# A change to a kernel

A Trainium2 kernel in Tile. Each change is traced through the code before it is run; then its result is given, and at the end why.

## The inputs

From the reference program:

~~~python
D_MODEL = 1024
BATCH = 1
SEQ = 1024
DEPTH = 1
N_META = 16
HEAD_DIM = 64
MIX_WIDTH = D_MODEL
W_A = MIX_WIDTH // 2
W_B = MIX_WIDTH - W_A
N_HEADS_A = W_A // HEAD_DIM
N_HEADS_B = W_B // HEAD_DIM
CONV_A_WIDTH = 3
CONV_B_WIDTH = 31
IN_PROJ_WIDTH = 3 * W_A + 2 * W_B
D_FF = ((8 * D_MODEL // 3 + 255) // 256) * 256
RMS_EPS = 1e-6
LN_EPS = 1e-5
kernel_name = "hybrid_shortconv_conformer_block"
_drawn_inputs = setup_inputs
def setup_inputs(seed: int = 0) -> dict:
    key = jax.random.key(seed)
    ks = jax.random.split(key, 20)
    f32 = jnp.float32
    def nrm(k, shape, scale):
        return jax.random.normal(k, shape, f32) * scale
    def gain(k, n):
        return jnp.ones((DEPTH, n), f32) + 0.05 * jax.random.normal(k, (DEPTH, n), f32)
    return {
        "x": jax.random.normal(ks[0], (BATCH, SEQ, D_MODEL), f32),
        "meta_tokens": nrm(ks[1], (N_META, D_MODEL), 1.0),
        "pre_mix_norm": gain(ks[2], D_MODEL),
        "w_in": nrm(ks[3], (DEPTH, D_MODEL, IN_PROJ_WIDTH), D_MODEL ** -0.5),
        "conv_a_w": nrm(ks[4], (DEPTH, CONV_A_WIDTH, W_A), CONV_A_WIDTH ** -0.5),
        "conv_b_w": nrm(ks[5], (DEPTH, CONV_B_WIDTH, W_B), CONV_B_WIDTH ** -0.5),
        "conv_b_bias": nrm(ks[6], (DEPTH, W_B), 0.02),
        "ln_b_gain": gain(ks[7], W_B),
        "ln_b_bias": nrm(ks[8], (DEPTH, W_B), 0.02),
        "w_out": nrm(ks[9], (DEPTH, MIX_WIDTH, D_MODEL), MIX_WIDTH ** -0.5),
        "post_mix_norm": gain(ks[10], D_MODEL),
        "pre_ffn_norm": gain(ks[11], D_MODEL),
        "w_gate": nrm(ks[12], (DEPTH, D_MODEL, D_FF), D_MODEL ** -0.5),
        "w_up": nrm(ks[13], (DEPTH, D_MODEL, D_FF), D_MODEL ** -0.5),
        "w_down": nrm(ks[14], (DEPTH, D_FF, D_MODEL), D_FF ** -0.5),
        "post_ffn_norm": gain(ks[15], D_MODEL),
    }
def setup_inputs(seed=0):
    import zlib
    import numpy as np
    out = dict(_drawn_inputs(seed))
    spreads = {}
    factors = {'conv_b_bias': 3.372, 'ln_b_bias': 6.503}
    for name, (base, spread) in spreads.items():
        noise = np.random.default_rng([zlib.crc32(name.encode()), seed]).standard_normal(out[name].shape)
        drawn = base * np.exp(spread * noise) if base else spread * noise
        out[name] = __import__('jax').numpy.asarray(drawn.astype(out[name].dtype))
    for name, factor in factors.items():
        out[name] = (out[name] * factor).astype(out[name].dtype)
    return out
~~~

## The kernel

This version passes the check below.

~~~python
from contextlib import ExitStack
import concourse.bass as bass
import concourse.tile as tile
from concourse import mybir
from concourse.masks import make_identity
from concourse._compat import with_exitstack
F32 = mybir.dt.float32
F32R = mybir.dt.float32r
I32 = mybir.dt.int32
AF = mybir.ActivationFunctionType
ALU = mybir.AluOpType
PSUM = bass.MemoryType.PSUM
P = 128
D = 1024
SEQ = 1024
META = 16
PAD = 4
TT = PAD + META + SEQ
T3 = TT // 3
CA = 3
CB = 31
TC = SEQ + CA - 1
C3 = TC // 3
G0 = CB - 1 - META - PAD
DFF = 2816
KD = D // P
NF = DFF // P
NP = NF // 2
HALF = SEQ // 2
RMS_EPS = 1e-6
LN_EPS = 1e-5
MAGIC = 1597463007.0
RSCALE = -1.0 / 8192.0
LOW = 2000
HEAD = (1, 6, 7, 7)
O_MIX = 0
O_CA = O_MIX + KD
O_CB = O_CA + 4 * CA
O_CBB = O_CB + 4 * CB
O_LG = O_CBB + 4
O_LB = O_LG + 4
NPAR = O_LB + 4
@with_exitstack
def hybrid_block(ctx: ExitStack, tc: tile.TileContext, xT, x, w_in, w_out, w_gate, w_up, w_down, par, g_post, g_ffn, g_out, out):
    nc = tc.nc
    const = ctx.enter_context(tc.tile_pool(name="const", bufs=1))
    dram = ctx.enter_context(tc.tile_pool(name="dram", bufs=1, space=bass.MemoryType.DRAM))
    wp = ctx.enter_context(tc.tile_pool(name="wp", bufs=3))
    xg = ctx.enter_context(tc.tile_pool(name="xg", bufs=8))
    sm = ctx.enter_context(tc.tile_pool(name="sm", bufs=2))
    tp = ctx.enter_context(tc.tile_pool(name="tp", bufs=5))
    pa = ExitStack()
    aux = pa.enter_context(tc.tile_pool(name="aux", bufs=2, space=PSUM))
    ident = const.tile([P, P], F32, name="ident")
    make_identity(nc, ident)
    pw = aux.tile([P, 512], F32, tag="a", name="warm")
    for i in range(12):
        nc.tensor.matmul(pw[:, :P], ident, ident, start=True, stop=True)
    ones = const.tile([P, P], F32, name="ones")
    nc.vector.memset(ones, 1.0 / 512.0)
    pr = const.tile([P, NPAR], F32, name="pr")
    def big(name, dt=F32R, pool=None):
        return (pool or xg).tile([P, 2 * TT if pool is None else 4 * HALF], dt, tag="x", name=name)
    def blocks(t):
        return t[:, : 4 * HALF].rearrange("p (a b) -> p a b", a=4)
    def load_unit(src, name):
        ws = wp.tile([P, D], F32, tag="ws", name=f"ws_{name}", bufs=3)
        nc.sync.dma_start(ws, src)
        return ws
    def split_unit(ws, name, eng=None):
        wh = wp.tile([P, D], F32R, tag="wh", name=f"wh_{name}")
        wl = wp.tile([P, D], F32R, tag="wl", name=f"wl_{name}")
        nc.scalar.copy(wh, ws)
        (eng or nc.gpsimd).tensor_tensor(wl, ws, wh.bitcast(F32), op=ALU.subtract)
        return wh, wl
    def unit(src, name, eng=None):
        return split_unit(load_unit(src, name), name, eng)
    def mm3(o, lh, ll, rh, rl, start, stop, again=False):
        nc.tensor.matmul(o, lh, rh, start=start, stop=False, skip_group_check=again)
        nc.tensor.matmul(o, lh, rl, start=False, stop=False, skip_group_check=again)
        nc.tensor.matmul(o, ll, rh, start=False, stop=stop, skip_group_check=again)
    def rsqrt_n(ss, inv_n, eps, n, name, more=None):
        v = sm.tile([P, 16], F32, tag="v", name=f"v_{name}")
        b = sm.tile([P, 16], I32, tag="b", name=f"b_{name}")
        s = sm.tile([P, 16], F32, tag="s", name=f"s_{name}")
        t = sm.tile([P, 16], F32, tag="tt", name=f"t_{name}")
        v, b, s, t = v[:, :n], b[:, :n], s[:, :n], t[:, :n]
        nc.vector.tensor_scalar(v, ss, inv_n, eps, op0=ALU.mult, op1=ALU.add)
        if more is not None:
            nc.vector.tensor_scalar(v, more, inv_n, v, op0=ALU.mult, op1=ALU.add)
        nc.vector.tensor_scalar(b, v.bitcast(I32), 1, None, op0=ALU.logical_shift_right)
        nc.vector.tensor_scalar(s.bitcast(I32), b, -1.0, MAGIC, op0=ALU.mult, op1=ALU.add)
        for k in (3.0, 12.0, 768.0):
            if n == 1:
                nc.vector.tensor_scalar(t, s, v, s, op0=ALU.mult, op1=ALU.mult)
            else:
                nc.vector.tensor_tensor(t, s, s, op=ALU.mult)
                nc.vector.tensor_tensor(t, t, v, op=ALU.mult)
            nc.vector.scalar_tensor_tensor(s, t, k, s, op0=ALU.subtract, op1=ALU.mult)
        return s
    p1 = ExitStack()
    ya = ExitStack()
    yap = ya.enter_context(tc.tile_pool(name="yap", bufs=8, side="right"))
    gp = p1.enter_context(tc.tile_pool(name="gp", bufs=4))
    ct = p1.enter_context(tc.tile_pool(name="ct", bufs=2))
    ps1 = p1.enter_context(tc.tile_pool(name="ps1", bufs=2, space=PSUM))
    def units_in(m):
        return w_in[m]
    M_B, M_C, M_H, M_V, M_G = 0, 4, 8, 12, 16
    nc.scalar.dma_start(pr, par)
    xhb = [big(f"xh{j}").rearrange("p (a b) -> p a b", a=2) for j in range(4)]
    xlb = [big(f"xl{j}").rearrange("p (a b) -> p a b", a=2) for j in range(4)]
    for t in xhb + xlb:
        nc.gpsimd.memset(t[:, :, :PAD].bitcast(F32), 0.0)
    xh = [xhb[k // 2][:, k % 2, :] for k in range(KD)]
    xl = [xlb[k // 2][:, k % 2, :] for k in range(KD)]
    def load_x(k):
        t = tp.tile([P, TT], F32, tag="t", name=f"xs{k}")[:, PAD:]
        nc.sync.dma_start(t, xT[k])
        return t
    w0 = {}
    for n in ("g0", "v0"):
        w0[n] = [wp.tile([P, D], dt, tag=tag, name=f"{tag}_in_{n}", bufs=3) for dt, tag in ((F32, "ws"), (F32R, "wh"), (F32R, "wl"))]
    def load_w0(n, m, c):
        nc.sync.dma_start(w0[n][0][:, c], units_in(m)[:, c])
    def split_w0(n, c):
        ws, wh, wl = w0[n]
        nc.scalar.copy(wh[:, c], ws[:, c])
        nc.vector.tensor_tensor(wl[:, c], ws[:, c], wh[:, c].bitcast(F32), op=ALU.subtract)
    sa = [gp.tile([P, G0 + TT], F32, tag="g", name=f"sa{j}")[:, G0 + PAD :] for j in range(2)]
    def split_x(k):
        h, l, t = xh[k][:, PAD:], xl[k][:, PAD:], xs[k]
        g = pr[:, O_MIX + k : O_MIX + k + 1]
        nc.scalar.activation(h, t, AF.Copy, scale=g)
        nc.vector.scalar_tensor_tensor(l, t, g, h.bitcast(F32), op0=ALU.mult, op1=ALU.subtract)
    def square_x(k):
        t = xs[k]
        if k < 2:
            nc.scalar.activation(sa[k], t, AF.Square)
        else:
            nc.scalar.activation(t, t, AF.Square)
            j = int(k in (3, 5))
            (nc.vector, nc.gpsimd)[j].tensor_tensor(sa[j], sa[j], t, op=ALU.add)
    xs = {}
    cut = [slice(0, 2 * P), slice(2 * P, D)]
    for j in range(2):
        load_w0("g0", M_G, cut[j])
        xs[j] = load_x(j)
        load_w0("v0", M_V, cut[j])
    for k in range(2, KD):
        xs[k] = load_x(k)
    for j in range(2):
        split_w0("g0", cut[j])
        split_x(j)
        split_w0("v0", cut[j])
    for k in range(KD):
        if k >= 2:
            split_x(k)
        square_x(k)
    wg0, wv0 = w0["g0"][1:], w0["v0"][1:]
    pg0 = ps1.tile([P, 3, 512], F32, tag="p", name="p_g0")
    pv0 = ps1.tile([P, 3, 512], F32, tag="p", name="p_v0")
    def mm_k(p, w, k, t0, n, parts):
        ks = slice(k * P, (k + 1) * P)
        for j in range(parts):
            ts_ = slice(t0 + j * n, t0 + (j + 1) * n)
            mm3(p[:, j, :n], w[0][:, ks], w[1][:, ks], xh[k][:, ts_], xl[k][:, ts_], k == 0, k == KD - 1)
    for k in range(KD):
        mm_k(pg0, wg0, k, 0, T3, 3)
        mm_k(pv0, wv0, k, 0, T3, 3)
    NT = SEQ // P
    ss = aux.tile([P, 512], F32, tag="a", name="ss_x")
    nc.vector.tensor_tensor(sa[0], sa[0], sa[1], op=ALU.add)
    for i in range(NT + 1):
        c = slice(META + i * P, META + (i + 1) * P) if i < NT else slice(0, META)
        nc.tensor.matmul(ss[: c.stop - c.start, i : i + 1], sa[0][:, c], ones[:, :1], start=True, stop=True)
    sx = sm.tile([P, 16], F32, tag="sx", name="sx")
    nc.gpsimd.memset(sx, 1.0)
    nc.vector.tensor_copy(sx[:, :NT], ss[:, :NT])
    nc.vector.tensor_copy(sx[:META, NT : NT + 1], ss[:META, NT : NT + 1])
    rx = rsqrt_n(sx[:, : NT + 1], 512.0 / D, RMS_EPS, NT + 1, "x")
    rB = gp.tile([P, TT], F32, tag="rB", name="rB", bufs=1)
    nc.gpsimd.memset(rB[:, :PAD], 0.0)
    for i0, i1 in ((NT, NT + 1), (0, 4), (4, 8)):
        pb = aux.tile([P, 512], F32, tag="a", name=f"pb_x{i0}")
        for i in range(i0, i1):
            n = P if i < NT else META
            nc.tensor.transpose(pb[:, (i - i0) * P : (i - i0) * P + n], rx[:n, i : i + 1].broadcast_to([n, P]), ident[:n, :n])
        n = META if i0 == NT else 512
        o = PAD if i0 == NT else PAD + META + i0 * P
        nc.scalar.activation(rB[:, o : o + n], pb[:, :n], AF.Copy, scale=RSCALE)
    r2 = gp.tile([P, TT], F32, tag="r2", name="r2", bufs=1)
    nc.gpsimd.tensor_tensor(r2, rB, rB, op=ALU.mult)
    rB3 = rB.rearrange("p (a b) -> p a b", a=3)
    gpad = []
    def glu(a, pgt, pvt, first):
        sg = tp.tile([P, TT], F32, tag="t", name=f"sg{a}")
        sg3 = sg.rearrange("p (a b) -> p a b", a=3)
        if first:
            nc.scalar.copy(sg3, pgt[:, :, :T3])
            vs = tp.tile([P, TT], F32, tag="t", name=f"vs{a}")
            nc.scalar.copy(vs.rearrange("p (a b) -> p a b", a=3), pvt()[:, :, :T3])
            nc.vector.tensor_tensor(sg, sg, rB, op=ALU.mult)
        else:
            nc.vector.tensor_tensor(sg3, pgt[:, :, :T3], rB3, op=ALU.mult)
        nc.scalar.activation(sg, sg, AF.Sigmoid)
        nc.gpsimd.tensor_tensor(sg, sg, rB, op=ALU.mult)
        gt = gp.tile([P, G0 + TT], F32, tag="g", name=f"g{a}")
        nc.gpsimd.memset(gt[:, :G0], 0.0)
        if first:
            nc.vector.tensor_tensor(gt[:, G0:], vs, sg, op=ALU.mult)
        else:
            nc.vector.tensor_tensor(gt[:, G0:].rearrange("p (a b) -> p a b", a=3), pvt()[:, :, :T3], sg3, op=ALU.mult)
        gpad.append(gt)
    z = [gp.tile([P, SEQ], F32, tag="z", name=f"z{a}") for a in range(4)]
    wb = lambda a, j: pr[:, O_CB + a * CB + j : O_CB + a * CB + j + 1]
    def conv_head(a):
        nc.scalar.activation(z[a], gpad[a][:, 0:SEQ], AF.Identity, scale=wb(a, 0), bias=pr[:, O_CBB + a : O_CBB + a + 1])
        for j in range(1, HEAD[a]):
            t = ct.tile([P, SEQ], F32, tag="ct", name=f"ct{a}{j}")
            nc.scalar.activation(t, gpad[a][:, j : j + SEQ], AF.Copy, scale=wb(a, j))
            nc.gpsimd.tensor_tensor(z[a], z[a], t, op=ALU.add)
    def conv_tail(pieces, psum=True):
        if psum:
            acc = [aux.tile([P, 512], F32, tag="a", name=f"acc{a}{hf}") for a, hf in pieces]
        else:
            acc = [z[a][:, hf * HALF : (hf + 1) * HALF] for a, hf in pieces]
        first = min(HEAD[a] for a, hf in pieces)
        for j in range(first, CB):
            for (a, hf), p in zip(pieces, acc):
                if j < HEAD[a]:
                    continue
                o = z[a][:, hf * HALF : (hf + 1) * HALF]
                s = gpad[a][:, hf * HALF + j : hf * HALF + j + HALF]
                nc.vector.scalar_tensor_tensor(o if j == CB - 1 else p, s, wb(a, j), o if j == HEAD[a] else p, op0=ALU.mult, op1=ALU.add)
    yh, yl = [None] * 8, [None] * 8
    yb = {}
    def chunk_sum(t, src):
        nc.vector.tensor_tensor(t, src(0), src(1), op=ALU.add)
        nc.vector.tensor_tensor(t, t, src(2), op=ALU.add)
        nc.vector.tensor_tensor(t, t, src(3), op=ALU.add)
        return t
    def spread(col, name):
        pb = aux.tile([P, 512], F32, tag="a", name=f"pb_{name}")
        for i in range(4):
            nc.tensor.transpose(pb[:, i * P : (i + 1) * P], col[:, i : i + 1].broadcast_to([P, P]), ident)
        return pb
    def layer_norm(hf):
        hs = slice(hf * HALF, (hf + 1) * HALF)
        zs = chunk_sum(ct.tile([P, SEQ], F32, tag="ct", name=f"zs{hf}")[:, :HALF], lambda a: z[a][:, hs])
        pm = aux.tile([P, 512], F32, tag="a", name=f"pm{hf}")
        nc.tensor.matmul(pm, ones, zs, start=True, stop=True)
        sq = [ct.tile([P, SEQ], F32, tag="ct", name=f"sq{hf}{i}") for i in range(2)]
        for a in range(4):
            nc.vector.tensor_tensor(z[a][:, hs], z[a][:, hs], pm, op=ALU.subtract)
            nc.scalar.activation(sq[a // 2][:, (a % 2) * HALF : (a % 2 + 1) * HALF], z[a][:, hs], AF.Square)
        vs = chunk_sum(sq[0][:, :HALF], lambda a: sq[a // 2][:, (a % 2) * HALF : (a % 2 + 1) * HALF])
        pst = aux.tile([P, 512], F32, tag="a", name=f"pst{hf}")
        for i in range(4):
            nc.tensor.matmul(pst[:, i : i + 1], vs[:, i * P : (i + 1) * P], ones[:, :1], start=True, stop=True)
        var = sm.tile([P, 16], F32, tag="var", name=f"var{hf}")
        nc.vector.tensor_copy(var[:, :4], pst[:, :4])
        r = rsqrt_n(var[:, :4], 1.0, LN_EPS, 4, f"ln{hf}")
        pv = spread(r, f"r{hf}")
        for a in range(4):
            if yh[4 + a] is None:
                if a % 2 == 0:
                    for j in "hl":
                        yb[j] = big(f"yb{j}{a}")[:, : 2 * SEQ].rearrange("p (a b) -> p a b", a=2)
                yh[4 + a] = yb["h"][:, a % 2, :]
                yl[4 + a] = yb["l"][:, a % 2, :]
            zz = z[a][:, hs]
            nc.vector.scalar_tensor_tensor(zz, zz, RSCALE, pv, op0=ALU.mult, op1=ALU.mult)
            nc.scalar.activation(zz, zz, AF.Silu, scale=pr[:, O_LG + a : O_LG + a + 1], bias=pr[:, O_LB + a : O_LB + a + 1])
            nc.scalar.copy(yh[4 + a][:, hs], zz)
            nc.vector.tensor_tensor(yl[4 + a][:, hs], zz, yh[4 + a][:, hs].bitcast(F32), op=ALU.subtract)
    def later():
        return tc.high_priority(offset=-LOW)
    glu(0, pg0, lambda: pv0, True)
    with later():
        conv_head(0)
    def proj(m, name, t0, n, parts):
        w = unit(units_in(m), name)
        p = ps1.tile([P, 3, 512], F32, tag="p", name=f"p_{name}")
        for k in range(KD):
            mm_k(p, w, k, t0, n, parts)
        return p
    def background(a):
        with later():
            conv_head(a)
            if a == 1:
                conv_tail([(0, 0), (0, 1)])
            elif a == 2:
                conv_tail([(1, 0), (2, 0)])
            elif a == 3:
                conv_tail([(3, 0), (1, 1)])
    for a in range(1, 4):
        pgt = proj(M_G + a, f"in_g{a}", 0, T3, 3)
        glu(a, pgt, lambda: proj(M_V + a, f"in_v{a}", 0, T3, 3), False)
        background(a)
    T0 = PAD + META
    rC = r2[:, T0 - CA + 1 :]
    rS = rB[:, T0:]
    for a in range(4):
        pc = proj(M_C + a, f"in_c{a}", T0 - CA + 1, C3, 3)
        cs = tp.tile([P, TT], F32, tag="t", name=f"cs{a}")[:, :TC]
        cs3 = cs.rearrange("p (a b) -> p a b", a=3)
        nc.scalar.copy(cs3, pc[:, :, :C3])
        nc.gpsimd.tensor_tensor(cs, cs, rC, op=ALU.mult)
        ph = proj(M_H + a, f"in_h{a}", T0 - CA + 1, C3, 3)
        nc.vector.tensor_tensor(cs3, ph[:, :, :C3], cs3, op=ALU.mult)
        wa = lambda j: pr[:, O_CA + a * CA + j : O_CA + a * CA + j + 1]
        cv = tp.tile([P, TT], F32, tag="t", name=f"cv{a}")[:, :SEQ]
        nc.scalar.activation(cv, cs[:, 0:SEQ], AF.Copy, scale=wa(0))
        for j in range(1, CA):
            u = tp.tile([P, TT], F32, tag="t", name=f"u{a}{j}")[:, :SEQ]
            nc.scalar.activation(u, cs[:, j : j + SEQ], AF.Copy, scale=wa(j))
            nc.gpsimd.tensor_tensor(cv, cv, u, op=ALU.add)
        nc.gpsimd.tensor_tensor(cv, cv, rS, op=ALU.mult)
        pb = proj(M_B + a, f"in_b{a}", T0, HALF, 2)
        cv2 = cv.rearrange("p (a b) -> p a b", a=2)
        nc.vector.tensor_tensor(cv2, pb[:, 0:2, :], cv2, op=ALU.mult)
        h = yap.tile([P, SEQ], F32R, tag="y", name=f"yh{a}")
        l = yap.tile([P, SEQ], F32R, tag="y", name=f"yl{a}")
        nc.scalar.copy(h, cv)
        nc.vector.tensor_tensor(l, cv, h.bitcast(F32), op=ALU.subtract)
        yh[a], yl[a] = h, l
        if a == 1:
            layer_norm(0)
            with later():
                conv_tail([(2, 1), (3, 1)], psum=False)
    gB = {}
    for name, src in (("post", g_post), ("ffn", g_ffn)):
        t = tp.tile([P, TT], F32, tag="t", name=f"gB_{name}")[:, :D]
        nc.scalar.dma_start(t, src.broadcast_to([P, D]))
        nc.scalar.mul(t, t, RSCALE)
        gB[name] = t
    layer_norm(1)
    p1.close()
    bp = ctx.enter_context(tc.tile_pool(name="bp", bufs=2))
    p2 = ExitStack()
    hp = p2.enter_context(tc.tile_pool(name="hp", bufs=4))
    ps2 = pa.enter_context(tc.tile_pool(name="ps2", bufs=6, space=PSUM))
    jp = ya.enter_context(tc.tile_pool(name="jp", bufs=2))
    hd = [dram.tile([P, D], F32, tag=f"hd{i}", name=f"hd{i}") for i in range(KD)]
    def leave_psum(i, p):
        jk = jp.tile([P, D], F32, tag="jk", name=f"jk{i}")
        s1 = sm.tile([P, 16], F32, tag="s1", name=f"s1_{i}", bufs=3)
        for q in range(2):
            d = slice(q * 512, (q + 1) * 512)
            sq = jp.tile([P, 512], F32, tag="sq", name=f"sq{i}{q}")
            nc.scalar.activation(sq, p[q], AF.Square, accum_out=s1[:, q : q + 1])
            nc.vector.tensor_tensor(jk[:, d], p[q], gB["post"][:, d], op=ALU.mult)
        return jk, s1
    def post_mix(i, jk, s1):
        h = hp.tile([P, D], F32, tag="h", name=f"h{i}")
        nc.sync.dma_start(h, x[i * P : (i + 1) * P, :])
        r1 = rsqrt_n(s1[:, 0:1], 1.0 / D, RMS_EPS, 1, f"pm{i}", s1[:, 1:2])
        nc.vector.scalar_tensor_tensor(h, jk, r1, h, op0=ALU.mult, op1=ALU.add)
        nc.sync.dma_start(hd[i], h)
        return h
    raw = {}
    def ffn_norm(i, h):
        n = tp.tile([P, TT], F32, tag="t", name=f"hn{i}")[:, :D]
        s2 = sm.tile([P, 16], F32, tag="s2", name=f"s2_{i}")
        nc.scalar.activation(n, h, AF.Square, accum_out=s2[:, 0:1])
        r2 = rsqrt_n(s2[:, 0:1], 1.0 / D, RMS_EPS, 1, f"pf{i}")
        nc.vector.scalar_tensor_tensor(n, h, r2, gB["ffn"], op0=ALU.mult, op1=ALU.mult)
        return n
    def turn(i, n):
        c = slice((i % 4) * P, (i % 4 + 1) * P)
        for q in range(2):
            pt = aux.tile([P, 512], F32, tag="a", name=f"pt{i}_{q}")
            for k in range(4):
                nc.tensor.transpose(pt[:, k * P : (k + 1) * P], n[:, (4 * q + k) * P : (4 * q + k + 1) * P], ident)
            p4 = pt.rearrange("p (a b) -> p a b", a=4)
            nc.scalar.copy(raw[q, i // 4][:, :, c], p4)
            if (q, i // 4) == (0, 0):
                nc.vector.tensor_copy(B11[0][:, :, c], p4)
                nc.vector.tensor_tensor(B11[1][:, :, c], p4, B11[0][:, :, c].bitcast(F32), op=ALU.subtract)
    B11 = [blocks(big(f"B11{j}", pool=bp)) for j in "hl"]
    for q, t in ((0, 0), (1, 1), (0, 1), (1, 0)):
        raw[q, t] = blocks(big(f"raw{q}{t}", F32))
    for grp in ((0, 1, 2), (3, 4, 5), (6, 7)):
        pm = {i: [ps2.tile([P, 512], F32, tag="p", name=f"po{i}{q}") for q in range(2)] for i in grp}
        for k in range(KD):
            w = unit(w_out[k], f"o{grp[0]}_{k}")
            for i in grp:
                c = slice(i * P, (i + 1) * P)
                for q in range(2):
                    d = slice(q * 512, (q + 1) * 512)
                    mm3(pm[i][q], yh[k][:, c], yl[k][:, c], w[0][:, d], w[1][:, d], k == 0, k == KD - 1)
        left = {i: leave_psum(i, pm[i]) for i in grp}
        if grp[-1] < KD - 1:
            for i in grp:
                turn(i, ffn_norm(i, post_mix(i, *left[i])))
    order_ = ExitStack()
    order_.enter_context(tc.manual_schedule())
    late = {i: post_mix(i, *left[i]) for i in grp}
    late = {i: ffn_norm(i, late[i]) for i in grp}
    ya.close()
    p2.close()
    rp = ctx.enter_context(tc.tile_pool(name="rp", bufs=5, side="right", reuse_waits="tile"))
    st = ctx.enter_context(tc.tile_pool(name="st", bufs=13, reuse_waits="tile"))
    psf = None
    def bank(name):
        return (psf or ps2).tile([P, 512], F32, tag="p", name=name)
    def piece(name):
        return st.tile([P, 512], F32, tag="s", name=name)
    def add(o, a, b, eng=None):
        (eng or nc.vector).tensor_tensor(o, a, b, op=ALU.add)
    def sub(o, a, b, eng=None):
        (eng or nc.vector).tensor_tensor(o, a, b, op=ALU.subtract)
    def mul(o, a, b, eng=None):
        (eng or nc.vector).tensor_tensor(o, a, b, op=ALU.mult)
    n_ops = [0]
    def operand(src, name):
        t = wp.tile([P, 2, 512], F32R, tag=("wh", "wl")[n_ops[0] % 2], name=f"op_{name}")
        n_ops[0] += 1
        nc.scalar.copy(t[:, 0, :], src)
        sub(t[:, 1, :], src, t[:, 0, :].bitcast(F32))
        return t
    def split_big(src, name, pools):
        o = [blocks(big(f"{name}{j}", pool=p)) for j, p in zip("hl", pools)]
        for h in range(2):
            s = slice(2 * h, 2 * h + 2)
            nc.scalar.copy(o[0][:, s, :], src[:, s, :])
            sub(o[1][:, s, :], src[:, s, :], o[0][:, s, :].bitcast(F32))
        return o
    def halves(f, o, a, b):
        for h in range(2):
            s = slice(2 * h, 2 * h + 2)
            f(o[:, s, :], a[:, s, :], b[:, s, :])
    names = ("A11", "A12", "A22", "S1", "S2", "S3", "S4")
    gd = {n: [dram.tile([P, 512], F32, tag=f"gd{n}_{j}", name=f"gd{n}_{j}") for j in range(NP)] for n in names}
    class Pair:
        def __init__(self, j):
            self.j, self.w, self.pb, self.v = j, [], {}, {}
            for m, src in enumerate((w_gate, w_up)):
                u = []
                for i in range(2):
                    if (m + i) % 2:
                        t = tp.tile([P, TT], F32, tag="t", name=f"u{j}{m}{i}")[:, :D]
                    else:
                        t = wp.tile([P, D], F32, tag="ws", name=f"u{j}{m}{i}")
                    nc.sync.dma_start(t, src[i * NP + j])
                    u.append(t)
                self.w.append((u[0][:, :512], u[0][:, 512:], u[1][:, :512], u[1][:, 512:]))
        def a_side(self, n, m):
            a11, a12, a21, a22 = self.w[m]
            if n == 1:
                s = a11
            elif n == 6:
                s1 = self.v["S1", m] = piece(f"S1{self.j}{m}")
                add(s1, a21, a22)
                sub(a21, a11, a21)
                sub(a11, s1, a11)
                s = a11
            elif n == 2:
                s = a12
            elif n == 5:
                s = self.v["S1", m]
            elif n == 7:
                s = a21
            elif n == 3:
                sub(a12, a12, a11)
                s = a12
            else:
                s = a22
            return operand(s, f"{n}_{self.j}{m}")
        def product(self, n, ops):
            where = {1: "x1", 2: "x1", 6: "y1", 5: "y2", 7: "x2", 4: "x2", 3: "y3"}[n]
            for m in range(2):
                if n not in (2, 4):
                    self.pb[where, m] = bank(f"{where}{self.j}{m}")
                p = self.pb[where, m]
                for k in range(4):
                    ks = slice(k * P, (k + 1) * P)
                    mm3(p, ops[m][:, 0, ks], ops[m][:, 1, ks], X[n][0][:, k, :], X[n][1][:, k, :], n not in (2, 4) and k == 0, k == 3, n in (2, 4))
            return lambda: [self.leave(n, m, self.pb[where, m]) for m in range(2)]
        def leave(self, n, m, p):
            v, j = self.v, self.j
            if n == 1:
                v["U2", m] = piece(f"U2{j}{m}")
                nc.scalar.copy(v["U2", m], p)
            elif n == 6:
                add(v["U2", m], p, v["U2", m])
            elif n == 2:
                if m == 0:
                    v["G11"] = piece(f"G11{j}")
                    nc.scalar.activation(v["G11"], p, AF.Silu)
                else:
                    mul(v["G11"], p, v["G11"])
                    self.store("A11", v["G11"])
            elif n == 5:
                v["U4", m] = piece(f"U4{j}{m}")
                add(v["U4", m], p, v["U2", m])
            elif n == 7:
                v["C22", m] = piece(f"C22{j}{m}")
                add(v["C22", m], p, v["U4", m])
                self.glu("C22", m)
            elif n == 3:
                add(v["U4", m], p, v["U4", m])
                self.glu("U4", m)
            else:
                add(v["U2", m], p, v["U2", m])
                self.glu("U2", m)
                if m == 1:
                    self.sums()
        def glu(self, c, m):
            v = self.v
            if m == 0:
                nc.scalar.activation(v[c, 0], v[c, 0], AF.Silu)
            else:
                mul(v[c, 0], v[c, 0], v[c, 1], nc.gpsimd)
        def store(self, name, t):
            nc.sync.dma_start(gd[name][self.j], t)
        def sums(self):
            v = self.v
            g11, g12, g21, g22 = v["G11"], v["U2", 0], v["U4", 0], v["C22", 0]
            self.store("A12", g12)
            self.store("A22", g22)
            s1 = piece(f"GS1{self.j}")
            add(s1, g21, g22, nc.gpsimd)
            self.store("S1", s1)
            sub(g21, g11, g21, nc.gpsimd)
            self.store("S3", g21)
            s2 = piece(f"GS2{self.j}")
            sub(s2, s1, g11, nc.gpsimd)
            self.store("S2", s2)
            s4 = piece(f"GS4{self.j}")
            sub(s4, g12, s2, nc.gpsimd)
            self.store("S4", s4)
    X = {1: B11}
    r11, r21, r12, r22 = raw[0, 0], raw[1, 0], raw[0, 1], raw[1, 1]
    def prepare():
        halves(sub, r11, r12, r11)
        X[5] = split_big(r11, "T1", (None, None))
        halves(sub, r11, r22, r11)
        X[6] = split_big(r11, "T2", (rp, rp))
        X[3] = split_big(r22, "B22", (rp, rp))
        halves(sub, r12, r22, r12)
        halves(sub, r21, r21, r11)
        X[7] = split_big(r12, "T3", (None, None))
        X[4] = split_big(r21, "T4", (None, rp))
    pairs = {0: Pair(0), 1: Pair(1)}
    order = [(j, n) for n in (1, 2) for j in range(2)] + [(j, n) for j in range(2) for n in (6, 5, 7, 3, 4)]
    order += [(j, n) for j in range(2, NP) for n in (1, 6, 2, 5, 7, 3, 4)]
    def a_side(s):
        if s >= len(order):
            return
        j, n = order[s]
        if n == 1 and 2 <= j + 1 < NP and j:
            pairs[j + 1] = Pair(j + 1)
        made[s] = [pairs[j].a_side(n, m) for m in range(2)]
    made = {}
    LEAD = 2
    last = None
    for s in range(LEAD):
        a_side(s)
    for s, (j, n) in enumerate(order):
        if s == 2:
            pa.close()
            psf = ctx.enter_context(tc.tile_pool(name="psf", bufs=8, space=PSUM, reuse_waits="tile"))
        done = pairs[j].product(n, made.pop(s))
        if s < 2:
            turn(6 + s, late[6 + s])
            if s == 0:
                X[2] = split_big(r21, "B21", (None, None))
            else:
                prepare()
        if last:
            last()
        a_side(s + LEAD)
        last = done
    gO = tp.tile([P, TT], F32, tag="t", name="gB_out")[:, :D]
    nc.scalar.dma_start(gO, g_out.broadcast_to([P, D]))
    nc.scalar.mul(gO, gO, RSCALE)
    hold = {n: blocks(big(n, F32, p)) for n, p in (("E1", rp), ("E5", rp), ("D11", None), ("D22", None))}
    E1, E5, D11, D22 = (hold[n] for n in ("E1", "E5", "D11", "D22"))
    QX = [bank(f"qx{i}") for i in range(4)]
    QY = [bank(f"qy{i}") for i in range(4)]
    ssq = [[sm.tile([P, 16], F32, tag="sp", name=f"sp{t}{dh}", bufs=4) for dh in range(2)] for t in range(2)]
    def squares(i, dh, src):
        jk = piece(f"jo{i}{dh}")
        nc.scalar.activation(jk, src, AF.Square, accum_out=ssq[i // 4][dh][:, i % 4 : i % 4 + 1])
    hr = {}
    def residual(ti):
        hr[ti] = tp.tile([P, TT], F32, tag="t", name=f"hr{ti}")[:, :D]
        nc.sync.dma_start(hr[ti], hd[ti])
    def scale(ti, r, parts, q):
        y, dq = parts[q], slice(q * 512, (q + 1) * 512)
        if q == 1:
            nc.scalar.activation(y, y, AF.Copy, scale=r)
            add(y, y, hr[ti][:, dq], nc.gpsimd)
        else:
            nc.vector.scalar_tensor_tensor(y, y, r, hr[ti][:, dq], op0=ALU.mult, op1=ALU.add)
        return lambda eng: eng.dma_start(out[ti * P : (ti + 1) * P, dq], y)
    work, made, loads = [], {}, {}
    def down(n, an, bside, banks, begin, leave):
        for j in range(NP - 2):
            work.append([n, j, an, bside, [(banks[i], i, j, begin and j == 0, False, not begin, None) for i in range(4)]])
        work.append([n, NP - 2, an, bside, []])
        work.append([n, NP - 1, an, bside, [(banks[i], i, j, False, j == NP - 1, not begin, leave) for i in range(4) for j in (NP - 2, NP - 1)]])
    def load(s):
        if s < len(work):
            n, j, an = work[s][:3]
            if s < 3:
                loads[s] = wp.tile([P, D], F32, tag="ws", name=f"a{n}_{j}")[:, :512]
            elif s < 6:
                loads[s] = tp.tile([P, TT], F32, tag="t", name=f"a{n}_{j}")[:, :512]
            else:
                loads[s] = piece(f"a{n}_{j}")
            nc.sync.dma_start(loads[s], gd[an][j])
    ready = {}
    def bsum(s):
        if s < len(work):
            ready[s] = work[s][3](work[s][1])
    def sides(s):
        bsum(s + 1)
        if s < len(work):
            n, j, an = work[s][:3]
            made[n, j] = operand(loads.pop(s), f"da{n}_{j}"), operand(ready.pop(s), f"db{n}_{j}")
    AHEAD = 6
    def run():
        bsum(0)
        for s in range(LEAD):
            sides(s)
        last()
        todo = []
        for s, (n, _, _, _, mms) in enumerate(work):
            for bank_, i, j, b, e, again, leave in mms:
                c = slice(i * P, (i + 1) * P)
                oa, ob = made[n, j]
                mm3(bank_, oa[:, 0, c], oa[:, 1, c], ob[:, 0, :], ob[:, 1, :], b, e, again)
                if e:
                    todo.append(lambda f=leave, i=i, b=bank_: f(i, b))
            load(s + AHEAD)
            sides(s + LEAD)
            if n == 3 and s % NP == 0:
                for ti in range(4):
                    residual(ti)
            if mms and not mms[-1][4]:
                for f in todo[:4]:
                    f()
                todo = todo[4:] + after
                after.clear()
        order_.close()
        for f in todo:
            f()
    after = []
    g0, g1 = gO[:, :512], gO[:, 512:]
    def in_place(f, o, a, b):
        def made(j):
            f(wd[j][o], wd[j][a], wd[j][b])
            return wd[j][o]
        return made
    def leave5(i, p):
        nc.scalar.copy(E5[:, i, :], p)
    def leave1(i, p):
        nc.scalar.copy(E1[:, i, :], p)
    def leave2(i, p):
        squares(i, 0, p)
        mul(D11[:, i, :], p, g0)
    def leave6(i, p):
        add(E1[:, i, :], p, E1[:, i, :])
        sub(E5[:, i, :], E1[:, i, :], E5[:, i, :], nc.gpsimd)
    def leave7(i, p):
        t = D22[:, i, :]
        add(t, p, E1[:, i, :])
        squares(4 + i, 1, t)
        mul(t, t, g1, nc.gpsimd)
    def finish3():
        tot = sm.tile([P, 16], F32, tag="tot", name="tot0")
        add(tot[:, :4], ssq[0][0][:, :4], ssq[0][1][:, :4])
        r = rsqrt_n(tot[:, :4], 1.0 / D, RMS_EPS, 4, "out0")
        def one(ti):
            parts = (D11[:, ti, :], E1[:, ti, :])
            st_ = [scale(ti, r[:, ti : ti + 1], parts, q) for q in range(2)]
            after.append(lambda: [f(nc.sync) for f in st_] + [residual(4 + ti)])
        return [lambda ti=ti: one(ti) for ti in range(4)]
    def leave3(i, p):
        t = E1[:, i, :]
        add(t, p, t)
        squares(i, 1, t)
        mul(t, t, g1, nc.gpsimd)
        if i == 3:
            after.append(lambda: after.extend(finish3()))
    def leave4(i, p):
        t = E5[:, i, :]
        add(t, p, t)
        squares(4 + i, 0, t)
        mul(t, t, g0, nc.gpsimd if i < 2 else nc.vector)
        a, b = (ssq[1][dh][:, i : i + 1] for dh in range(2))
        r = rsqrt_n(a, 1.0 / D, RMS_EPS, 1, f"out{4 + i}", b)
        for q in range(2):
            scale(4 + i, r, (t, D22[:, i, :]), q)(nc.sync)
    down(1, "A11", lambda j: wd[j][0], QX, True, leave1)
    down(5, "S1", in_place(sub, 0, 1, 0), QY, True, leave5)
    down(2, "A12", lambda j: wd[j][2], QX, False, leave2)
    down(6, "S2", in_place(sub, 0, 3, 0), QY, False, leave6)
    down(7, "S3", in_place(sub, 1, 3, 1), QX, True, leave7)
    down(3, "S4", lambda j: wd[j][3], QY, True, leave3)
    down(4, "A22", in_place(sub, 2, 2, 0), QX, False, leave4)
    wd = []
    for j in range(NP):
        t = big(f"wd{j}", F32, {0: bp, 1: bp, 2: rp, 3: rp, 10: rp}.get(j))[:, : 2 * D].rearrange("p (a b) -> p a b", a=4)
        nc.sync.dma_start(t, w_down[j].rearrange("p a (b c) -> p (a b) c", b=2))
        wd.append([t[:, i, :] for i in range(4)])
        if j in (1, 3, 5):
            load(j - 1)
            load(j)
    run()
_OUT = (1, SEQ, D)
def kernel(**inputs):
    import numpy as np
    import concourse.bacc as bacc
    from concourse.bass_utils import run_bass_kernel_spmd
    a = {k: np.asarray(v) for k, v in inputs.items()}
    def cols(v, n):
        v = v.reshape(-1, n, P)
        return np.transpose(v, (2, 1, 0)).reshape(P, -1)
    x = a["x"][0]
    tokens = np.concatenate([a["meta_tokens"], x], axis=0)
    par = np.concatenate(
        [
            cols(a["pre_mix_norm"], KD),
            cols(a["conv_a_w"][0], 4),
            cols(a["conv_b_w"][0], 4),
            cols(a["conv_b_bias"], 4),
            cols(a["ln_b_gain"], 4),
            cols(a["ln_b_bias"], 4),
        ],
        axis=1,
    )
    def units(w, n):
        return w.reshape(KD, P, n, P).transpose(2, 1, 0, 3).reshape(n, P, D)
    arrays = {
        "xT": np.ascontiguousarray(tokens.T).reshape(KD, P, META + SEQ),
        "x_tok": x,
        "w_in_u": units(a["w_in"][0], 20),
        "w_out_u": a["w_out"][0].reshape(KD, P, D),
        "w_gate_u": units(a["w_gate"][0], NF),
        "w_up_u": units(a["w_up"][0], NF),
        "w_down_u": a["w_down"][0].reshape(2, NP, P, D).transpose(1, 2, 0, 3),
        "par": par,
        "g_post": a["post_mix_norm"],
        "g_ffn": a["pre_ffn_norm"],
        "g_out": a["post_ffn_norm"],
    }
    arrays = {k: np.ascontiguousarray(v) for k, v in arrays.items()}
    nc = bacc.Bacc("TRN2", target_bir_lowering=False, num_devices=1)
    args = [nc.dram_tensor(k, v.shape, mybir.dt.from_np(v.dtype), kind="ExternalInput").ap() for k, v in arrays.items()]
    args.append(nc.dram_tensor("out", (SEQ, D), F32, kind="ExternalOutput").ap())
    with tile.TileContext(nc, schedule_with_timeline_sim=True) as tc:
        hybrid_block(tc, *args)
    r = run_bass_kernel_spmd(nc, [arrays], core_ids=[0])
    return r.results[0]["out"].reshape(_OUT)
~~~

## The check

Each version is built for the chip and then run in the instruction-level simulator with its race detector on. The run must end, and the outputs must be finite and agree with the reference within bounds. A version can fail by a data race, a semaphore race, a deadlock, NaN or inf, wrong values, a read of memory that it has not written, or a refusal by the build. The simulator fills memory that was never written with NaN and refuses most reads of bytes that still belong to an earlier tile. Tile gives a tile its slot at its first write; tiles of one tag take their slots in the order in which the code first writes them, while other ready work may be reordered; a deadlock over slots is found when the kernel is built.

## Change 1, to the kernel above

~~~diff
--- before.py
+++ after.py
@@ -367,6 +367,26 @@
         r2 = rsqrt_n(s2[:, 0:1], 1.0 / D, RMS_EPS, 1, f"pf{i}")
         nc.vector.scalar_tensor_tensor(n, h, r2, gB["ffn"], op0=ALU.mult, op1=ALU.mult)
         return n
+    def residual_x(i):
+        h = hp.tile([P, D], F32, tag="h", name=f"h{i}")
+        nc.sync.dma_start(h, x[i * P : (i + 1) * P, :])
+        return h
+    def norm_two(grp, left, hs):
+        v = sm.tile([P, 16], F32, tag="s2", name="late1")
+        for q, i in enumerate(grp):
+            nc.vector.tensor_tensor(v[:, q : q + 1], left[i][1][:, 0:1], left[i][1][:, 1:2], op=ALU.add)
+        r = rsqrt_n(v[:, :2], 1.0 / D, RMS_EPS, 2, "pml")
+        v2 = sm.tile([P, 16], F32, tag="s2", name="late2")
+        n = {}
+        for q, i in enumerate(grp):
+            nc.vector.scalar_tensor_tensor(hs[i], left[i][0], r[:, q : q + 1], hs[i], op0=ALU.mult, op1=ALU.add)
+            n[i] = tp.tile([P, TT], F32, tag="t", name=f"hn{i}")[:, :D]
+            nc.scalar.activation(n[i], hs[i], AF.Square, accum_out=v2[:, q : q + 1])
+            nc.sync.dma_start(hd[i], hs[i])
+        r = rsqrt_n(v2[:, :2], 1.0 / D, RMS_EPS, 2, "pfl")
+        for q, i in enumerate(grp):
+            nc.vector.scalar_tensor_tensor(n[i], hs[i], r[:, q : q + 1], gB["ffn"], op0=ALU.mult, op1=ALU.mult)
+        return n
     def turn(i, n):
         c = slice((i % 4) * P, (i % 4 + 1) * P)
         for q in range(2):
@@ -394,15 +414,7 @@
         if grp[-1] < KD - 1:
             for i in grp:
                 turn(i, ffn_norm(i, post_mix(i, *left[i])))
-    order_ = ExitStack()
-    order_.enter_context(tc.manual_schedule())
-    late = {i: post_mix(i, *left[i]) for i in grp}
-    late = {i: ffn_norm(i, late[i]) for i in grp}
-    ya.close()
-    p2.close()
-    rp = ctx.enter_context(tc.tile_pool(name="rp", bufs=5, side="right", reuse_waits="tile"))
-    st = ctx.enter_context(tc.tile_pool(name="st", bufs=13, reuse_waits="tile"))
-    psf = None
+    st = psf = None
     def bank(name):
         return (psf or ps2).tile([P, 512], F32, tag="p", name=name)
     def piece(name):
@@ -435,19 +447,23 @@
     gd = {n: [dram.tile([P, 512], F32, tag=f"gd{n}_{j}", name=f"gd{n}_{j}") for j in range(NP)] for n in names}
     class Pair:
         def __init__(self, j):
-            self.j, self.w, self.pb, self.v = j, [], {}, {}
+            self.j, self.u, self.pb, self.v = j, {}, {}, {}
+            if j >= 2:
+                for i in range(2):
+                    self.load(i)
+        def load(self, i):
+            j = self.j
             for m, src in enumerate((w_gate, w_up)):
-                u = []
-                for i in range(2):
-                    if (m + i) % 2:
-                        t = tp.tile([P, TT], F32, tag="t", name=f"u{j}{m}{i}")[:, :D]
-                    else:
-                        t = wp.tile([P, D], F32, tag="ws", name=f"u{j}{m}{i}")
-                    nc.sync.dma_start(t, src[i * NP + j])
-                    u.append(t)
-                self.w.append((u[0][:, :512], u[0][:, 512:], u[1][:, :512], u[1][:, 512:]))
+                if (m + i) % 2 if j >= 2 else i == 1 or (m, j) == (0, 0):
+                    t = tp.tile([P, TT], F32, tag="t", name=f"u{j}{m}{i}")[:, :D]
+                else:
+                    t = wp.tile([P, D], F32, tag="ws", name=f"u{j}{m}{i}")
+                nc.sync.dma_start(t, src[i * NP + j])
+                self.u[m, i] = t
         def a_side(self, n, m):
-            a11, a12, a21, a22 = self.w[m]
+            a11, a12 = self.u[m, 0][:, :512], self.u[m, 0][:, 512:]
+            if n not in (1, 2):
+                a21, a22 = self.u[m, 1][:, :512], self.u[m, 1][:, 512:]
             if n == 1:
                 s = a11
             elif n == 6:
@@ -533,44 +549,93 @@
             self.store("S4", s4)
     X = {1: B11}
     r11, r21, r12, r22 = raw[0, 0], raw[1, 0], raw[0, 1], raw[1, 1]
-    def prepare():
-        halves(sub, r11, r12, r11)
-        X[5] = split_big(r11, "T1", (None, None))
-        halves(sub, r11, r22, r11)
-        X[6] = split_big(r11, "T2", (rp, rp))
-        X[3] = split_big(r22, "B22", (rp, rp))
-        halves(sub, r12, r22, r12)
-        halves(sub, r21, r21, r11)
-        X[7] = split_big(r12, "T3", (None, None))
-        X[4] = split_big(r21, "T4", (None, rp))
-    pairs = {0: Pair(0), 1: Pair(1)}
+    def tsums(i):
+        c = slice(i * P, (i + 1) * P)
+        sub(r11[:, :, c], r12[:, :, c], r11[:, :, c])
+        sub(T2r[:, :, c], r22[:, :, c], r11[:, :, c])
+    def split_lo(o, src):
+        for h in range(2):
+            s = slice(2 * h, 2 * h + 2)
+            sub(o[1][:, s, :], src[:, s, :], o[0][:, s, :].bitcast(F32))
+    def pair(name, pools):
+        return [blocks(big(f"{name}{j}", pool=p)) for j, p in zip("hl", pools)]
+    def copy_hi(o, src):
+        for h in range(2):
+            s = slice(2 * h, 2 * h + 2)
+            nc.scalar.copy(o[0][:, s, :], src[:, s, :])
     order = [(j, n) for n in (1, 2) for j in range(2)] + [(j, n) for j in range(2) for n in (6, 5, 7, 3, 4)]
     order += [(j, n) for j in range(2, NP) for n in (1, 6, 2, 5, 7, 3, 4)]
+    pairs = {}
     def a_side(s):
         if s >= len(order):
             return
         j, n = order[s]
-        if n == 1 and 2 <= j + 1 < NP and j:
+        if j + 1 < NP and (n == 1 and j >= 2 or n == 6 and j == 1):
             pairs[j + 1] = Pair(j + 1)
         made[s] = [pairs[j].a_side(n, m) for m in range(2)]
     made = {}
     LEAD = 2
+    order_ = ExitStack()
+    order_.enter_context(tc.manual_schedule())
+    late_h = {i: residual_x(i) for i in grp}
+    pairs = {0: Pair(0), 1: Pair(1)}
+    pairs[0].load(0)
+    pairs[1].load(0)
+    a_side(0)
+    late = norm_two(grp, left, late_h)
+    pairs[0].load(1)
+    del late_h, left
+    ya.close()
+    p2.close()
+    rp = ctx.enter_context(tc.tile_pool(name="rp", bufs=5, side="right", reuse_waits="tile"))
+    st = ctx.enter_context(tc.tile_pool(name="st", bufs=13, reuse_waits="tile"))
+    psf = None
+    X[2] = pair("B21", (None, None))
+    copy_hi(X[2], r21)
+    for h in range(2):
+        sub(X[2][1][:, 2 * h : 2 * h + 2, :], r21[:, 2 * h : 2 * h + 2, :], X[2][0][:, 2 * h : 2 * h + 2, :].bitcast(F32), nc.gpsimd)
+    T2r = blocks(big("T2r", F32))
+    a_side(1)
+    tsums(0)
+    tsums(1)
     last = None
-    for s in range(LEAD):
-        a_side(s)
+    def t2():
+        X[6] = pair("T2", (rp, rp))
+        copy_hi(X[6], T2r)
+        split_lo(X[6], T2r)
+    def t1():
+        X[5] = pair("T1", (None, rp))
+        copy_hi(X[5], r11)
+        split_lo(X[5], r11)
+    def t3():
+        halves(sub, r12, r22, r12)
+        X[7] = pair("T3", (rp, rp))
+        copy_hi(X[7], r12)
+        split_lo(X[7], r12)
+    def b22():
+        X[3] = pair("B22", (None, None))
+        copy_hi(X[3], r22)
+        split_lo(X[3], r22)
+    def t4():
+        halves(sub, r21, r21, T2r)
+        X[4] = pair("T4", (None, None))
+        copy_hi(X[4], r21)
+        split_lo(X[4], r21)
+    extra = {1: t2, 2: t1, 3: t3, 4: b22, 5: t4}
     for s, (j, n) in enumerate(order):
         if s == 2:
             pa.close()
             psf = ctx.enter_context(tc.tile_pool(name="psf", bufs=8, space=PSUM, reuse_waits="tile"))
         done = pairs[j].product(n, made.pop(s))
         if s < 2:
-            turn(6 + s, late[6 + s])
-            if s == 0:
-                X[2] = split_big(r21, "B21", (None, None))
-            else:
-                prepare()
+            turn(6 + s, late.pop(6 + s))
+            tsums(2 + s)
         if last:
             last()
+        if s == 2:
+            pairs[1].load(1)
+        if s in extra:
+            extra[s]()
         a_side(s + LEAD)
         last = done
     gO = tp.tile([P, TT], F32, tag="t", name="gB_out")[:, :D]
@@ -588,20 +653,21 @@
     def residual(ti):
         hr[ti] = tp.tile([P, TT], F32, tag="t", name=f"hr{ti}")[:, :D]
         nc.sync.dma_start(hr[ti], hd[ti])
-    def scale(ti, r, parts, q):
+    def scale(ti, r, parts, q, both=False):
         y, dq = parts[q], slice(q * 512, (q + 1) * 512)
-        if q == 1:
+        if q == 1 and not both:
             nc.scalar.activation(y, y, AF.Copy, scale=r)
             add(y, y, hr[ti][:, dq], nc.gpsimd)
         else:
             nc.vector.scalar_tensor_tensor(y, y, r, hr[ti][:, dq], op0=ALU.mult, op1=ALU.add)
         return lambda eng: eng.dma_start(out[ti * P : (ti + 1) * P, dq], y)
     work, made, loads = [], {}, {}
-    def down(n, an, bside, banks, begin, leave):
-        for j in range(NP - 2):
+    def down(n, an, bside, banks, begin, leave, held=2):
+        for j in range(NP - held):
             work.append([n, j, an, bside, [(banks[i], i, j, begin and j == 0, False, not begin, None) for i in range(4)]])
-        work.append([n, NP - 2, an, bside, []])
-        work.append([n, NP - 1, an, bside, [(banks[i], i, j, False, j == NP - 1, not begin, leave) for i in range(4) for j in (NP - 2, NP - 1)]])
+        for j in range(NP - held, NP - 1):
+            work.append([n, j, an, bside, []])
+        work.append([n, NP - 1, an, bside, [(banks[i], i, j, False, j == NP - 1, not begin, leave) for i in range(4) for j in range(NP - held, NP)]])
     def load(s):
         if s < len(work):
             n, j, an = work[s][:3]
@@ -641,9 +707,9 @@
                 for ti in range(4):
                     residual(ti)
             if mms and not mms[-1][4]:
-                for f in todo[:4]:
+                for f in todo[:2]:
                     f()
-                todo = todo[4:] + after
+                todo = todo[2:] + after
                 after.clear()
         order_.close()
         for f in todo:
@@ -690,18 +756,18 @@
         t = E5[:, i, :]
         add(t, p, t)
         squares(4 + i, 0, t)
-        mul(t, t, g0, nc.gpsimd if i < 2 else nc.vector)
+        mul(t, t, g0, nc.gpsimd)
         a, b = (ssq[1][dh][:, i : i + 1] for dh in range(2))
         r = rsqrt_n(a, 1.0 / D, RMS_EPS, 1, f"out{4 + i}", b)
         for q in range(2):
-            scale(4 + i, r, (t, D22[:, i, :]), q)(nc.sync)
+            scale(4 + i, r, (t, D22[:, i, :]), q, i == 3)(nc.sync)
     down(1, "A11", lambda j: wd[j][0], QX, True, leave1)
     down(5, "S1", in_place(sub, 0, 1, 0), QY, True, leave5)
     down(2, "A12", lambda j: wd[j][2], QX, False, leave2)
     down(6, "S2", in_place(sub, 0, 3, 0), QY, False, leave6)
     down(7, "S3", in_place(sub, 1, 3, 1), QX, True, leave7)
     down(3, "S4", lambda j: wd[j][3], QY, True, leave3)
-    down(4, "A22", in_place(sub, 2, 2, 0), QX, False, leave4)
+    down(4, "A22", in_place(lambda o, a, b: sub(o, a, b, nc.gpsimd), 2, 2, 0), QX, False, leave4, 3)
     wd = []
     for j in range(NP):
         t = big(f"wd{j}", F32, {0: bp, 1: bp, 2: rp, 3: rp, 10: rp}.get(j))[:, : 2 * D].rearrange("p (a b) -> p a b", a=4)
~~~

### Trace

1. The hunks in order.
- `residual_x`, `norm_two`: tags `h`, `s2`, `t`; a joint norm for token tiles 6 and 7.
- Old late block and early pool openings removed; `st = psf = None`.
- `Pair`: loads split by `load(i)`, with new tag choices for pairs 0 and 1 (`ws`, `t`).
- `prepare` replaced by `tsums`, `t1`..`t4`, `b22`, `T2r` (tag `x` in `xg` and `rp`).
- `a_side`: creation point of Pair(j+1). The manual section starts earlier relative to the loads.
- Main loop: `extra`, and `pairs[1].load(1)` at s == 2.
- `scale(both)`, `down(held)`, `todo[:2]`, gpsimd `mul` and `sub`.

2. `norm_two`: are all bytes written before they are read? Columns 0 and 1 of `v` are written by the two adds, and `rsqrt_n(v[:, :2], ...)` reads only those. `v2` gets columns 0 and 1 from `accum_out` before the second call. The two calls take two slots each of `v`, `b`, `s`, `tt` (bufs=2), and the first `r` is last read before the second call. The old form computed ss/D + eps + more/D; the new one adds first, giving the same value. For n=2 the branch computes s·s·v, the same quantity as n=1. `gB["post"]` already carries RSCALE inside `jk`, so `jk*r + h` is right. Scalar operands are fp32 [P,1] in SBUF, which is legal.

3. Are names bound when used? `a_side(0)` runs while `st` is None, but n=1 reaches only `operand`, which uses `wp`. `a_side(1)` is n=1 too. The first `piece` is in `leave(0,1)` at s=1, after `st` is opened. `tsums` reads `T2r`, bound just before its first call. `self.u[m, 1]` is read only for n not in (1, 2): pair 0 first at s=2 (order index 4), loaded before the loop; pair 1 at s=7 (index 9), loaded at s=2.

4. Tag `t`, five slots. On entry: `gB_post`, `gB_ffn`, and three rotating `hn`. First writes follow as u0_00, hn6, hn7, u0_01, u0_11. Can u0_11 block something it needs? The first four use the three old `hn` slots and `gB_post` (free after `leave_psum`). u0_11 waits for `gB_ffn`, whose last reader is the last DVE line of `norm_two`, ahead of `pairs[0].load(1)`. `norm_two` needs no later sync DMA. u1_01 and u1_11 at s=2 take hn6 and hn7, released by the transposes at s=0 and s=1.

5. Tag `ws`, three slots: u0_10, u1_00, u1_10. Pair(2) is created at s=7: u2_00 takes u0_10's slot (last read in `a_side(0,3)`, s=5). The two `t` loads take u0_00 and a pair-0 tile finished at s=6. u2_11 needs a pair-1 `ws`, last read in `a_side(1,3)`, emitted at s=10. The sync queue therefore stalls until then, with pair 0's stores from s=9 behind it. Does DVE need those stores' slots before s=10?
- `st` at s=7: U2×4, G11×2, U4×2, C22×2, S1×2 = 12 of 13.
- At s=9, after S1 of pair 1 and the m=1 partners go: 7, plus GS1, GS2, GS4 = 10, none relying on a store.
- s=10 adds none before `a_side(12)`, so that executes and the load proceeds. No cycle.

6. Tag `x` in `xg`, eight slots: four `yb`, four `raw`. B21 h/l, `T2r` and T1 h take the four `yb` slots once the output projection ends. r11 is last read in `t1` (s=2), r12 in `t3` (s=3); B22 h/l take those at s=4. r22 is last read in `b22`; `T2r` in `halves(sub, r21, r21, T2r)`, ahead of `copy_hi` in `t4` at s=5, so T4 h/l get both. `rp`: T2 two, T1 l one, T3 two = five. Each slot's last reader comes earlier in code.

7. Values: r11 becomes r12−r11 = T1, `T2r` = r22−T1, r12 becomes r22−r12, r21 becomes r21−T2, as before. Is any column read early? Tokens 4 and 5 fill columns 0 and 1 before `tsums(0)` and `tsums(1)`; `turn(6)` precedes `tsums(2)`, `turn(7)` precedes `tsums(3)`, and `t2` follows at s=1. r21 is raw[1,0], tokens 0–3, complete before `copy_hi(X[2], r21)`. r12 is overwritten at s=3, after all `tsums`. Uses: X[2] at s=2, X[6] at s=4 (made s=1), X[5] at s=5 (s=2), X[7] at s=6 (s=3), X[3] at s=7 (s=4), X[4] at s=8 (s=5). Every one is made first.

8. Operand slots, three per `wh`/`wl`: s, s+1, s+2 fit. In `down` with held=3, items 8, 9 and 10 are live together. At the j=8 step item 7 is consumed, so `sides` can make item 10. n=4 is the last phase, so no fourth item is requested. held=2 gives the former lists.

9. `todo[:2]` in phase 4, by j: j=0 runs leave3 0 and 1; j=1 leave3 2 and 3; j=2 the extender; j=3 and j=4 the four `one`; j=5 and j=6 the four store-and-`residual(4+ti)` entries; j=7 nothing. Steps 0–7 are the ones that flush, so the queue is empty before j=10 appends leave4, and `hr[4..7]` exist. In other phases four leaves drain at j=0 and j=1, before the alternate bank set returns. `hr4` takes the slot of `hr0`, whose scales were emitted at j=3.

10. Is the down phase's space changed? `xg` leaves the old r21 slot, B21×2, T1 h, B22×2, T4×2: wd4..wd9 then D11, D22 fit. wd8 and wd9 wait for product (10,3), already emitted and independent of later sync DMAs. `rp` gives wd2, wd3, wd10, E1, E5. Pool sizes do not change.

11. Engine rules: the moved subtractions and multiplications on gpsimd (`X[2][1]`, `wd[j][2]`, `t` times `g0`) have SBUF operands only; the Trainium skill bars that engine from PSUM, and none is touched. PSUM evacuations stay on ACT and DVE. Tile semaphores order these accesses across engines, in-place wd[j][2] after phase 2's read included.

12. Weighing: no fault was found. The riskiest new access is the u2_11 load stalling the sync queue; it is closed by `a_side(12)` at s=10 needing no slot that a queued store holds. The forecast is that the check passes.

Verdict before the run: it passes the check (chance of passing: 82 in 100).

### Result

The version passed the check.

## Why change 1 passed

A near version deadlocked:

~~~text
DeadlockException: Deadlock detected!
Tile hn7_3276 (needed by I-3277, InstActivation from kernel.py::384) is waiting for a slot of tag 't' of pool 'tp' (bufs=5); all of that tag's slots are held by gB_ffn_2157, hn6_3272, u000_3233, u011_3243, u100_3237.
If the tiles on a line above must be live at the same time, raise bufs= for their tag or give some of them another tag.
  line 821, in kernel: with tile.TileContext(nc, schedule_with_timeline_sim=True) as tc:
~~~

From that version to this one:

~~~diff
--- before.py
+++ after.py
@@ -455,5 +455,5 @@
             j = self.j
             for m, src in enumerate((w_gate, w_up)):
-                if (m + i + (j < 2)) % 2 or (i, j) == (1, 1):
+                if (m + i) % 2 if j >= 2 else i == 1 or (m, j) == (0, 0):
                     t = tp.tile([P, TT], F32, tag="t", name=f"u{j}{m}{i}")[:, :D]
                 else:
@@ -582,7 +582,7 @@
     pairs[0].load(0)
     pairs[1].load(0)
-    pairs[0].load(1)
     a_side(0)
     late = norm_two(grp, left, late_h)
+    pairs[0].load(1)
     del late_h, left
     ya.close()
~~~

The change holds because five slots of tag `t` cover what is live while `norm_two` runs. In this version the tag's first writes run u000, hn6, hn7, u001, u011. When hn7 is first written by its `Square`, only gB_ffn, u000 and hn6 are held, so hn7 is the fourth. u001 takes the fifth slot. u011 waits for gB_ffn, whose last reader, the final multiply of `norm_two`, stands before `pairs[0].load(1)`.

The near version issued `pairs[0].load(1)` before `a_side(0)` and `norm_two`, and its tag rule put u000, u011 and u100 on `t`. With gB_ffn and hn6 that makes exactly the five holders in the message. None could leave: gB_ffn and hn6 are read again after hn7's `Square`, u000 and u011 by later `a_side` calls, and u100 by `a_side(1)`, after `norm_two`. Under `manual_schedule()` those reads stay behind the blocked `Square`.

The moved line decides it. The new tag rule alone, with the early load, would hold u000, u001, u011, gB_ffn and hn6: five again (not run). The old rule with the late load counts gB_ffn, u000, u100, hn6, hn7, which fit (not run). The slot rule comes from the check's description and the message; the counts come from the code.

On a chip. No chip run of this version is shown, and a pass in the simulator leaves that open.

The trace in hindsight. The forecast was right. Step 4 decided it: its write order, and gB_ffn's last reader standing "ahead of `pairs[0].load(1)`", are what the near version breaks. Step 12 ranks the u211 load as riskiest; the near run shows the narrower place was hn7, which step 4 had closed. Step 5's recount holds: 12 pieces at s=7, 10 at s=9, and `a_side(12)` at s=10 takes no piece. The `todo` and operand counts in steps 8 and 9 also hold.

One false line is in step 1: "The manual section starts earlier relative to the loads". `order_` precedes the pair loads in both versions; what moved is `load(0)` of both pairs, now ahead of the late norms, while `pairs[0].load(1)` still follows them and `pairs[1].load(1)` waits until s == 2.

The pass settles the doubts about slots in steps 4, 5, 6 and 10 for the build and the simulator.

To carry over. When loads are hoisted inside a manually ordered section, list every live tile of the shared tag at each first write, and check that, if no slot is free, some holder's last access does not stay behind the write that needs its slot, be it by data, by its engine's order or through another slot or wait.
